# A change to a kernel

A Trainium2 kernel in raw Bass. Each change is traced through the code before it is run; then its result is given, and at the end why.

## The inputs

From the reference program:

~~~python
D_MODEL = 1024
BATCH = 1
SEQ = 512
DEPTH = 1
GRID_W = 64
CTX_LEN = 256
N_MIX_GROUPS = 4
D_GROUP = D_MODEL // N_MIX_GROUPS
D_MIX = N_MIX_GROUPS * D_GROUP
A_HEADS = 4
A_QK = 32
A_V = D_GROUP // A_HEADS
Q_BLOCK = 128
ROPE_BASE = 10000.0
B_HEADS = 4
B_DIM = D_GROUP // B_HEADS
WIN_R = 8
WIN_C = 16
POOL_SIZES = (2, 4, 8, 16)
POOL_CH = D_GROUP // len(POOL_SIZES)
HY_CH = D_GROUP
HY_ORDER = 2
HY_SHORT = 3
HY_BANDS = 16
HY_EMB = 1 + 2 * HY_BANDS
HY_HIDDEN = 64
HY_SIN_FREQ = 1.0
HY_MIN_DECAY = math.log(1e-2) / 1.5
HY_MAX_DECAY = math.log(1e-2) / 0.3
D_IN = 2 * A_HEADS * 2 * A_QK + A_HEADS * A_V + 3 * B_HEADS * B_DIM + D_GROUP + (HY_ORDER + 1) * HY_CH
N_EXPERTS = 16
N_EXPERT_GROUPS = 4
TOPK_GROUPS = 1
TOP_K = 2
D_EXPERT = 512
EPS = 1e-6
F32 = jnp.float32
ATTN_HEADS = 8
KV_HEADS = 2
Q_PER_KV = ATTN_HEADS // KV_HEADS
HEAD_DIM = 64
D_ATTN = ATTN_HEADS * HEAD_DIM
D_KV = KV_HEADS * HEAD_DIM
WINDOW = 128
BLOCK = 128
NUM_BUCKETS = 32
D_SSM = 512
def setup_inputs(seed=0):
    out = dict(first_inputs(seed))
    for name, value in second_inputs(seed + 1).items():
        if name != "x":
            out[name + "_2"] = value
    return out
def setup_inputs(seed=0):
    import zlib
    import numpy as np
    out = dict(_drawn_inputs(seed))
    spreads = {}
    factors = {'a_lambda': 8.0,
     'b_rpb': 8.0,
     'norm_gain_2': 8.0,
     'b_gate_2': 8.0,
     'attn_sink_2': 8.0,
     'rel_bias_table_2': 3.624,
     'ssm_a_re_2': 64.0,
     'ssm_a_im_2': 47.6,
     'ssm_log_dt_2': 49.744,
     'ssm_b_re_2': 64.0,
     'ssm_b_im_2': 64.0,
     'ssm_c_re_2': 64.0,
     'ssm_c_im_2': 64.0,
     'b_glu_2': 39.57}
    for name, (base, spread) in spreads.items():
        noise = np.random.default_rng([zlib.crc32(name.encode()), seed]).standard_normal(out[name].shape)
        drawn = base * np.exp(spread * noise) if base else spread * noise
        out[name] = jnp.asarray(drawn.astype(out[name].dtype))
    for name, factor in factors.items():
        out[name] = (out[name] * factor).astype(out[name].dtype)
    return out
~~~

## The kernel

This version passes the check below. Parts that the changes do not touch are left out, as marked.

~~~python
from contextlib import ExitStack
import math
import numpy as np
import concourse.bass as bass
from concourse import mybir
F32 = mybir.dt.float32
F32R = mybir.dt.float32r
ALU = mybir.AluOpType
ACT = mybir.ActivationFunctionType
AX_X = mybir.AxisListType.X
P = 128
D = 1024
KD = D // P
T = 512
C = 256
TC = T + C
QT = T // P
KT = TC // P
EPS = 1e-6
SLAB = 4096
RING = 3
# ... lines 22 to 36 left out
EXPERTS, EGROUPS, PER_GROUP = 16, 4, 4
DE = 512
PICKS = 2
OVER_MAX = (PICKS * T - 1) // P
# ... lines 41 to 75 left out
def turns(a, n):
    if a != "b":
        yield from [("s", 0, c) for c in range(2 if a == "a" else 1)]
    for i in range(n + 1):
        ahead, behind = i + 1 < n and not (a == "b" and i == 0), i >= 1
# ... lines 81 to 104 left out
        key = SECOND_CONV[turn[1]]
# ... lines 106 to 109 left out
def units_of_block_one():
# ... lines 111 to 124 left out
        u += [unit_of(a, turn) for turn in turns(a, QT * HEADS)]
        if a == "b":
            u += [((a, "ot", QT - 1), "act")]
# ... lines 128 to 134 stand in the diff
        self.at, self.released = {}, {}
        self.order = [k for k, _ in units]
        self.by = dict(units)
        assert len(self.by) == len(units)
        count = {"act": 0, "dve": 0}
        for n, (key, engine) in enumerate(units):
# ... lines 141 to 206 left out
def two_blocks(nc, xT_d, ctxT_d, slabs_d, vec_d, row_d, small_d, tab_d, bias_b_d, moe_d, g_bias_d, ssm_B_d,
               ssm_C_d, u_scr, y_scr, stream_rows, y_rows, prep_scr, gate_scr, zs_scr, out_d):
    U = Units(units_of_block_one() + units_after_moe())
    slab_at = {k: n for n, k in enumerate(SLABS)}
    with ExitStack() as ctx:
# ... lines 212 to 218 left out
        def sem(name):
            return ctx.enter_context(nc.semaphore(name))
        PS = ctx.enter_context(nc.psum_tensor("PS", [P, 2 * PSLOTS, 512], F32))
        xT = sb("xT", [P, KD, T])
        gsq, gain4, nst = sb("gsq", [P, KD, 2]), sb("gain4", [P, KD]), sb("nst", [P, 2, QT])
        hT = sb("hT", [P, KD, TC])
        ring = sb("ring", [P, RING, SLAB])
# ... lines 226 to 230 left out
        ada_sel = sb("ada_sel", [P, 2])
        gain1 = sb("gain1", [P, 8, 2])
        gain2 = sb("gain2", [P, 8])
        rstd = sb("rstd", [P, TC])
# ... lines 235 to 244 left out
        def region(start, shape):
            n = int(np.prod(shape))
            assert start + n <= arena.shape[1], (start, shape)
            names = "abcd"[:len(shape)]
            flat = arena[:, start:start + n]
            if len(shape) == 1:
                return flat
            return flat.rearrange(f"p ({' '.join(names)}) -> p {' '.join(names)}",
                                  **{c: s for c, s in zip(names, shape)})
# ... lines 254 to 298 left out
        ring_flat = ring[:].rearrange("p a b -> p (a b)")
# ... lines 300 to 306 left out
        ssm_p = rstd[:, 0:15 * 2 * GP].rearrange("p (a b) -> p a b", a=15)
# ... lines 308 to 319 left out
        gain_diag, shift_diag, shift_rows = region(4096, [KD, P]), region(5120, [KD, P]), region(6144, [D])
        rt_tab = region(26816, [P + 2 * EXPERTS + OVER_MAX + QT + P])
# ... lines 322 to 327 stand in the diff
        moe_hi = region(8192, [QT, D])
        taken = region(12288, [D])
# ... lines 330 to 335 left out
        y_tile = region(15872, [D])
# ... lines 337 to 411 left out
        def rounded(x):
            return bass.AP(twin[x.tensor.name], x.offset, x.ap)
        def as_float(x):
            return rounded(x).bitcast(F32)
        def split_weights(n):
            if n < N_GATE:
                half = gate_half(n // 2).rearrange("p (k c) -> p k c", k=KD)
# ... lines 419 to 456 left out
        s_act_read = sem("s_act_read")
# ... lines 458 to 492 left out
        s_mean = sem("s_mean")
# ... lines 494 to 498 left out
        s_o = sem("s_o")
        s_pool_d = sem("s_pool_d")
# ... lines 501 to 513 stand in the diff
        s_taken_tr = sem("s_taken_tr")
        s_taken_hi, s_taken_lo = sem("s_taken_hi"), sem("s_taken_lo")
        s_moe_hi = [sem(f"s_moe_hi{j}") for j in range(3)]
        s_moe_lo = [sem(f"s_moe_lo{j}") for j in range(3)]
# ... lines 518 to 563 left out
        s_moe_w = [sem(f"s_moe_w{j}") for j in range(3)]
# ... lines 565 to 572 left out
        def bank(key, half):
            return PS[:, 2 * U.slot(key) + half, :]
        def both(key):
            s = U.slot(key)
            return PS[:, 2 * s:2 * s + 2, :].rearrange("p a b -> p (a b)")
        def banks_free(eng, key):
            was = U.before(key)
            if was is not None:
                eng.wait_ge(s_act_read if U.by[was] == "act" else s_dve_read, U.released[was])
        def read(eng, key):
            eng.wait_ge(s_act_read if U.by[key] == "act" else s_dve_read, U.released[key])
# ... lines 584 to 597 left out
        def _(sp):
# ... lines 599 to 601 left out
            sp.dma_start(ada_sel[:], tab_d["ada_sel"]).then_inc(s_small, 16)
# ... lines 603 to 606 left out
            def load(n):
# ... lines 608 to 613 left out
                sp.dma_start(ring[:, slot, cols], slabs_d[n, :, cols]).then_inc(s_slab[slot], 16)
# ... lines 615 to 621 left out
            def load_late(key):
                n = slab_at[key]
                sp.dma_start(ring[:, SLOT_OF[n], :], slabs_d[n]).then_inc(s_slab[SLOT_OF[n]], 16)
# ... lines 625 to 631 left out
            sp.dma_start(xT[:], xT_d).then_inc(s_x, 16)
# ... lines 633 to 635 left out
            sp.dma_start(tie_t[:], tab_d["tie"]).then_inc(s_tie_in, 16)
# ... lines 637 to 650 left out
            def stack(to, of, parts):
                for h in range(2):
                    for c in range(2):
                        rows = slice(64 * h + 32 * c, 64 * h + 32 * c + 32)
                        for b in parts:
                            sp.dma_start(as_float(to[32 * b:32 * b + 32, 2 * h + c:2 * h + c + 5:4]),
                                         as_float(of[rows])).then_inc(s_stack, 16)
# ... lines 658 to 665 left out
            sp.dma_start(y_rows[P * EXPERTS:], tab_d["no_token"].broadcast_to([P * OVER_MAX, D])).then_inc(s_y_clear, 16)
# ... lines 667 to 685 left out
                sp.dma_start(y_back[q], y_scr[P * q:P * q + P].rearrange("p (a n) -> p a n", a=2)).then_inc(s_yback, 16)
            filled(sp, ("wo", 1))
            for n in range(2):
# ... lines 689 to 697 stand in the diff
                return sp.value_load(expert_i[0:1, bass.ds(j, 1)], min_val=0, max_val=EXPERTS - 1)
            def load_w1_w3(j):
                e = expert_of(j)
                sp.wait_ge(s_moe_lo[0], 2 * j)
                sp.dma_start(ring[:, 0], moe_d[bass.ds(3 * e, 1)].rearrange("a p c -> p (a c)")).then_inc(s_moe_w[0], 16)
                sp.wait_ge(s_moe_lo[1], 2 * j)
                sp.dma_start(ring[:, 1], moe_d[bass.ds(3 * e + 1, 1)].rearrange("a p c -> p (a c)")).then_inc(s_moe_w[1], 16)
            def load_w2(j):
# ... lines 706 to 712 stand in the diff
            last = expert_of(tiles - 1)
            sp.wait_ge(s_moe_lo[0], 2 * tiles)
            sp.dma_start(ring[:, 0], moe_d[bass.ds(3 * last + 2, 1)].rearrange("a p c -> p (a c)")).then_inc(s_moe_w[0], 16)
            sp.wait_ge(s_moe_lo[1], 2 * tiles)
            load(N_BEFORE_MOE)
            sp.wait_ge(s_moe_lo[2], 2 * tiles - 2)
            load(N_BEFORE_MOE + 1)
            sp.wait_ge(s_moe_lo[2], 2 * tiles)
            load(N_BEFORE_MOE + 2)
            sp.wait_ge(s_moe_y, tiles)
# ... lines 723 to 785 left out
        def _(pool):
# ... lines 787 to 805 left out
            for q in range(Q_SSM):
# ... lines 807 to 815 left out
                pool.dma_start(prep_at(q, "D"), prep_D.rearrange("p a b -> p (a b)")).then_inc(s_out_ed, 16)
            pool.wait_ge(s_qk_hi, 3)
            nc.gpsimd.tensor_tensor(rounded(q_lo_b), q_b.rearrange("p j (i c) -> p j i c", c=256), as_float(q_hi_b),
                                    ALU.subtract).then_inc(s_qk_lo, 1)
            pool.wait_ge(s_qk_hi, 4)
            nc.gpsimd.tensor_tensor(rounded(k_lo_b), k_b, as_float(k_hi_b), ALU.subtract).then_inc(s_qk_lo, 1)
# ... lines 822 to 826 left out
            for level, half in enumerate((1, 1, 2, 4)):
# ... lines 828 to 830 left out
                else:
                    a, b, lo, hi = src[:, :, lo:hi - 2 * half], src[:, :, lo + 2 * half:hi], lo + half, hi - half
# ... lines 833 to 842 left out
                pool.wait_ge(s_pool, n)
                nc.gpsimd.tensor_tensor(pool_d[rows, group, :], pool_d[rows, group, :],
# ... lines 845 to 853 stand in the diff
                pool.indirect_dma_start(out=taken, out_offset=None, in_=stream_rows,
                                        in_offset=bass.IndirectOffsetOnAxis(ap=at_, axis=0)).then_inc(s_taken, 16)
# ... lines 856 to 858 left out
            with pool.Fori(0, tiles) as j:
                pool.wait_ge(s_taken_tr, j + 1)
                pool.wait_ge(s_taken, 16 * j + 16)
                nc.gpsimd.tensor_copy(tile_i, tokens_i[:, bass.ds(j + 1, 1)]).then_inc(s_tile_i, 1)
# ... lines 863 to 865 left out
            pool.wait_ge(s_rows, 16 * tiles + 16 * QT)
            pool.sem_inc(s_pool_go, 1)
            pool.wait_ge(s_route, 2)
            for t in range(QT):
                for side, to in enumerate((moe_y, moe_hi)):
                    pool.indirect_dma_start(out=to[:, t], out_offset=None, in_=y_rows,
                                            in_offset=bass.IndirectOffsetOnAxis(ap=row_i[:, side, t:t + 1], axis=0)
# ... lines 873 to 878 left out
            def load_rotations(q):
                pool.dma_start(ssm_E.rearrange("p a b c -> p (a b c)"), prep_at(q, "E")).then_inc(s_ed, 16)
                pool.dma_start(ssm_D.rearrange("p a b -> p (a b)"), prep_at(q, "D")).then_inc(s_ed, 16)
# ... lines 882 to 912 left out
            for half in range(2):
                pool.wait_ge(s_ba, 4 * half + 4)
                gates_back(1, 4 * half)
        @block.scalar
        def _(act):
            steps = [0]
            def then(ins):
                steps[0] += 1
                ins.then_inc(s_act, 1)
                act.wait_ge(s_act, steps[0])
# ... lines 923 to 926 left out
            def ada_copy(j):
# ... lines 928 to 930 left out
                nc.scalar.activation(ada_row, bank(("ada", j), 0), ACT.Copy).then_inc(s_act_read, 1)
# ... lines 932 to 937 left out
            def root(job, x):
                act.wait_ge(s_mean, job)
                nc.scalar.activation(x, x, ACT.Sqrt).then_inc(s_root, 1)
# ... lines 941 to 945 left out
            def spectrum(f):
                filled(act, ("spec", f))
                nc.scalar.activation(spec[:, f].rearrange("p a b -> p (a b)"), both(("spec", f)),
                                     ACT.Copy).then_inc(s_act_read, 1)
# ... lines 950 to 952 left out
            for k in range(KD):
                if k % 4 == 0:
                    spectrum(k // 4)
                nc.scalar.activation(sq[:, k, 0:T], xT[:, k], ACT.Square).then_inc(s_sq, 1)
# ... lines 957 to 962 left out
            for k in range(KD):
                act.wait_ge(s_hmul, 2 * k + 2)
                nc.scalar.activation(hT[:, k, 0:T], hT[:, k, 0:T], ACT.Identity,
                                     bias=mod[:, k, 0:1]).then_inc(s_h, 1)
                nc.scalar.activation(hT[:, k, T:TC], hT[:, k, T:TC], ACT.Identity,
                                     bias=mod[:, k, 1:2]).then_inc(s_h, 1)
            def copy_unit(key, dst, src, scale=1.0):
                filled(act, key)
                nc.scalar.activation(dst, src, ACT.Copy, scale=scale).then_inc(s_act_read, 1)
# ... lines 972 to 977 left out
            nc.scalar.activation(ssm_p[:, 10], ssm_p[:, 0], ACT.Exp, scale=float(STEP)).then_inc(s_ssm_e, 1)
# ... lines 979 to 1003 left out
            for c in range(6):
                nc.scalar.activation(hy_u[:, c], hy_raw[:, c, 1:T + 1], ACT.Identity, bias=V("short_b", c, c + 1),
                                     scale=V("short_w", 6 + c, 7 + c)).then_inc(s_conv0, 1)
# ... lines 1007 to 1011 left out
            nc.scalar.activation(rounded(q_hi_a), q_a, ACT.Copy).then_inc(s_qk_hi, 1)
            act.wait_ge(s_conv, 6)
            copy_unit(("u_tr", 0), hy_tm.rearrange("p a b -> p (a b)"), both(("u_tr", 0)))
            nc.scalar.activation(rounded(k_hi_a), by_256(k_a), ACT.Copy).then_inc(s_qk_hi, 1)
            act.wait_ge(s_lam, 1)
            nc.scalar.activation(lam[:, 2:4], lam[:, 0:2], ACT.Exp).then_inc(s_lam_e, 1)
            def out_tr(a, qt):
# ... lines 1019 to 1021 left out
                nc.scalar.activation(mixT[:, first:first + 2, P * qt:P * qt + P],
                                     bank(key, 0)[:, 0:2 * P].rearrange("p (a b) -> p a b", a=2),
                                     ACT.Copy).then_inc(s_act_read, 1)
            def high_b(i):
                if i == 9:
                    act.wait_ge(s_stack, 16 * 32)
                    read(act, ("bk_ctx",))
                    nc.scalar.activation(rounded(q_hi_b), q_b.rearrange("p j (i c) -> p j i c", c=256),
                                         ACT.Copy).then_inc(s_qk_hi, 1)
                if i == 11:
                    filled(act, ("fwd", 1, QT - 1))
                    nc.scalar.activation(rounded(k_hi_b), k_b, ACT.Copy).then_inc(s_qk_hi, 1)
            n = QT * HEADS
            for a in ("a", "b"):
                base = 0 if a == "a" else 2 * n
                for turn in turns(a, n):
                    key, reader = unit_of(a, turn)
                    i = turn[-1]
                    if turn[0] == "s":
# ... lines 1041 to 1045 left out
                        nc.scalar.activation(prob_a[:, i % 2, c] if a == "a" else prob_b[i % 2], both(key)[:, 0:TC], ACT.Exp,
                                             bias=stat[:, j % 8, 0:1], scale=1.0,
                                             accum_out=stat[:, j % 8, 1:2]).then_inc(s_act_read, 1)
                    elif turn[0] == "s_b":
# ... lines 1050 to 1053 left out
                        nc.scalar.activation(prob_b[turn[1]], both(key)[:, 0:TC], ACT.Exp, bias=stat[:, j % 8, 0:1], scale=1.0,
                                             accum_out=stat[:, j % 8, 1:2]).then_inc(s_act_read, 1)
                    elif turn[0] == "t":
# ... lines 1057 to 1061 left out
                        nc.scalar.activation(probT_a if a == "a" else probT_b, both(key)[:, 0:TC], ACT.Copy).then_inc(s_act_read, 1)
                    elif turn[0] == "conv":
                        if key[0] == "u_tr":
                            copy_unit(key, hy_tm.rearrange("p a b -> p (a b)"), both(key))
# ... lines 1066 to 1068 left out
                    elif turn[0] == "ot_a":
                        filled(act, key)
                        nc.scalar.activation(mixT[:, 0:2], both(key).rearrange("p (a b) -> p a b", a=2),
                                             ACT.Copy).then_inc(s_act_read, 1)
                    elif turn[0] == "ot":
                        out_tr(a, i)
                if a == "a":
                    root(3, o_root[:])
# ... lines 1077 to 1080 left out
            for g in range(2):
                ins = nc.scalar.activation(mixT[:, 4 + g], bank(key, g), ACT.Copy, scale=V("pool_scale", g, g + 1))
            ins.then_inc(s_act_read, 1)
            act.wait_ge(s_rt_w, 2)
            for out, scale in ((shift_diag, mod[:, 24:32, 0]), (gain_diag, gain2[:])):
                for k in range(KD):
# ... lines 1087 to 1092 stand in the diff
                if again:
                    act.wait_ge((s_w1x, s_w3x, s_moe_y)[n], j)
                for c in range(2):
                    cols = slice(2048 * c, 2048 * c + 2048)
                    nc.scalar.activation(rounded(moe_w_hi[n][:, cols]), ring[:, n, cols], ACT.Copy).then_inc(s_moe_hi[n], 1)
            for k in range(KD):
                act.wait_ge(s_x1, k + 1)
                nc.scalar.activation(sq_2[:, k], xT[:, k], ACT.Square).then_inc(s_sq, 1)
# ... lines 1101 to 1108 stand in the diff
            for t in range(QT):
                copy_unit(("h_tr", t), h_rows[:, t], both(("h_tr", t)), rt_rstd[:, t:t + 1])
            act.wait_ge(s_route, 1)
            tiles = act.value_load(tiles_i[0:1, 0:1], min_val=0, max_val=OVER_MAX) + EXPERTS
            act.wait_ge(s_y_clear, 16)
            def moe_y_out(j, first=False):
# ... lines 1115 to 1119 left out
                nc.scalar.activation(y_tile, PS[:, 6:8, :].rearrange("p a b -> p (a b)"), ACT.Copy).then_inc(s_y_act, 1)
                act.wait_ge(s_y_act, j + 1)
                act.dma_start(y_rows[bass.ds(P * j, P), :], y_tile).then_inc(s_rows, 16)
            def gT_high(j):
                act.wait_ge(s_moe_gtr, j + 1)
                nc.scalar.activation(rounded(moe_gT_hi.rearrange("p a b -> p (a b)")), PS[:, 4, :],
                                     ACT.Copy).then_inc(s_moe_gT_hi, 1)
            def moe_tile(j, behind):
                act.wait_ge(s_taken_tr, j + 1)
                if behind >= 1:
# ... lines 1130 to 1136 stand in the diff
                if behind >= 1:
                    moe_high(1, j)
                act.wait_ge(s_w1x, j + 1)
# ... lines 1140 to 1145 stand in the diff
                        act.wait_ge(s_rows, 16 * QT)
                    moe_high(2, j - 1, behind >= 2)
            moe_tile(0, 0)
            moe_tile(1, 1)
            with act.Fori(2, tiles) as j:
                moe_tile(j, 2)
            act.wait_ge(s_moe_w[0], 16 * tiles + 16)
            act.wait_ge(s_w1x, tiles)
            for c in range(2):
                cols = slice(2048 * c, 2048 * c + 2048)
                nc.scalar.activation(rounded(moe_w_hi[0][:, cols]), ring[:, 0, cols], ACT.Copy).then_inc(s_moe_hi[2], 1)
            moe_y_out(tiles - 2)
            gT_high(tiles - 1)
            moe_y_out(tiles - 1)
            def in2_high(n):
# ... lines 1161 to 1165 left out
                nc.scalar.activation(rounded(in_hi[n % 3]), in2_weights(n), ACT.Copy).then_inc(s_in_hi, 1)
            for n in range(3):
                in2_high(n)
# ... lines 1169 to 1175 stand in the diff
            def in2_unit(key):
                if key[0] == "q":
                    copy_unit(key, q_g[:, 2 * key[1]:2 * key[1] + 2], two(key), B_SCALE)
                elif key[0] == "kv":
                    filled(act, key)
                    nc.scalar.activation(v_T, bank(key, 1), ACT.Copy)
                    nc.scalar.activation(k_g[:, 0], bank(key, 0), ACT.Copy)
                    nc.scalar.activation(k_g[0:64, 1], bank(key, 0)[64:128], ACT.Copy)
                    nc.scalar.activation(k_g[64:128, 1], bank(key, 0)[0:64], ACT.Copy).then_inc(s_act_read, 1)
                elif key[0] == "u":
                    copy_unit(key, u_T[:, 2 * key[1]:2 * key[1] + 2], two(key))
                    if key[1] == 0:
                        copy_unit(("v_tr",), v_g.rearrange("p a b -> p (a b)"), bank(("v_tr",), 0))
                else:
                    z = z_a if key[0] == "za" else z_s
                    filled(act, key)
                    nc.scalar.activation(z[:, 2 * key[1]:2 * key[1] + 2], two(key), ACT.Silu).then_inc(s_act_read, 1)
# ... lines 1193 to 1198 left out
            def high(n):
# ... lines 1200 to 1209 left out
                nc.scalar.activation(rounded(w_hi[:, n % 2, 0:w.shape[1]]), w, ACT.Copy).then_inc(s_w_hi, 1)
            def gate_raw(n):
# ... lines 1212 to 1215 left out
                nc.scalar.activation(gate_stage[:, c], bank(key, 0), ACT.Identity,
                                     bias=V("b_gate", KD * c + m, KD * c + m + 1)).then_inc(s_act_read, 1)
# ... lines 1218 to 1220 left out
            def z_high(c):
# ... lines 1222 to 1225 left out
                nc.scalar.activation(rounded(z_hi[c]), z_a[:, c], ACT.Copy).then_inc(s_z_hi, 1)
            def ssm_step(kind, q, j=None):
# ... lines 1228 to 1230 left out
                elif kind == "kern":
# ... lines 1232 to 1236 left out
                    ins.then_inc(s_act_read, 1)
                elif kind == "sv":
# ... lines 1239 to 1245 left out
                    ins.then_inc(s_act_read, 1)
                else:
# ... lines 1248 to 1253 left out
                    ins.then_inc(s_act_read, 1)
            unsaved = []
            for round_, turn in enumerate_rounds(n):
# ... lines 1257 to 1275 left out
                if turn[0] == "s":
# ... lines 1277 to 1281 left out
                    for c in range(2):
                        ins = nc.scalar.activation(g_prob[:, i % 2, c, 0:cols], bank(key, c)[:, 0:cols], ACT.Exp,
                                                   bias=st[:, c:c + 1], accum_out=st[:, 2 + c:3 + c])
                    ins.then_inc(s_act_read, 1)
                elif turn[0] == "t":
# ... lines 1287 to 1289 left out
                    nc.scalar.activation(g_probT[:, :, 0:cols], two(key, cols), ACT.Copy).then_inc(s_act_read, 1)
# ... lines 1291 to 1300 left out
            for j in range(2):
                key = ("glu", j)
                filled(act, key)
                for c in range(2):
                    ins = nc.scalar.activation(glu_s[:, 2 * j + c], bank(key, c), ACT.Sigmoid,
                                               bias=V("b_glu", 2 * j + c, 2 * j + c + 1))
                ins.then_inc(s_act_read, 1)
                high(N_GATE + j)
            for c in range(4):
                act.wait_ge(s_ssm_out, c + 1)
                nc.scalar.activation(rounded(u_hi[:, c]), u_y[:, c], ACT.Copy).then_inc(s_u_hi, 1)
# ... lines 1312 to 1318 left out
            def merged_high(m):
                act.wait_ge(s_merged, m + 1)
                nc.scalar.activation(rounded(merged_hi[:, m]), merged[:, m], ACT.Copy).then_inc(s_m_hi, 1)
# ... lines 1322 to 1328 left out
            for n in range(N_GATE + 10 + KD, N_SPLIT):
                high(n)
# ... lines 1331 to 1337 stand in the diff
            def then(ins):
                steps[0] += 1
                ins.then_inc(s_dve, 1)
                dve.wait_ge(s_dve, steps[0])
# ... lines 1342 to 1379 left out
            for t in range(QT):
# ... lines 1381 to 1383 left out
                nc.vector.tensor_tensor(even_odd[:, 1, t], filt[:, t, :, 0], filt[:, t, :, 1],
                                        ALU.subtract).then_inc(s_eo, 1)
# ... lines 1386 to 1393 left out
            nc.vector.tensor_scalar(fnorm[:], bank(key, 0)[:, 0:8:2], EPS, None, ALU.add).then_inc(s_dve_read, 1)
            read(dve, key)
            dve.sem_inc(s_mean, 1)
# ... lines 1397 to 1399 left out
            def norm(key, n):
# ... lines 1401 to 1404 left out
                dve.sem_inc(s_mean, 1)
            def inverse(job, x):
                dve.wait_ge(s_root, job)
                then(nc.vector.reciprocal(x, x))
# ... lines 1409 to 1412 left out
            for k in range(KD):
                nc.vector.scalar_tensor_tensor(out=hT[:, k, 0:T], in0=xT[:, k], scalar=gain1[:, k, 0:1],
                                               in1=rstd[:, 0:T], op0=ALU.mult, op1=ALU.mult).then_inc(s_hmul, 1)
                nc.vector.scalar_tensor_tensor(out=hT[:, k, T:TC], in0=hT[:, k, T:TC], scalar=gain1[:, k, 1:2],
                                               in1=rstd[:, T:TC], op0=ALU.mult, op1=ALU.mult).then_inc(s_hmul, 1)
# ... lines 1418 to 1625 left out
            def low_part(n, x, hi, lo):
                dve.wait_ge(s_qk_hi, n + 1)
                nc.vector.tensor_tensor(rounded(lo), x, as_float(hi), ALU.subtract).then_inc(s_qk_lo, 1)
# ... lines 1629 to 1675 left out
            def mean_a():
# ... lines 1677 to 1679 left out
                nc.vector.tensor_scalar(o_root[:], o_root[:], 1.0 / VD, EPS, ALU.mult, ALU.add).then_inc(s_mean, 1)
# ... lines 1681 to 1720 left out
            dve.wait_ge(s_router_in, 16)
            experts = [P, KD, EXPERTS]
# ... lines 1723 to 1728 stand in the diff
                                    ALU.mult).then_inc(s_rt_w, 1)
            def moe_low(n, j):
                for c in range(2):
                    cols = slice(2048 * c, 2048 * c + 2048)
                    dve.wait_ge(s_moe_hi[n], 2 * j + c + 1)
                    nc.vector.tensor_tensor(rounded(moe_w_lo[n][:, cols]), ring[:, n, cols], as_float(moe_w_hi[n][:, cols]),
                                            ALU.subtract).then_inc(s_moe_lo[n], 1)
            for j in range(4):
                key = ("wo", j)
                filled(dve, key)
                for c in range(2):
                    m = 2 * j + c
                    ins = nc.vector.scalar_tensor_tensor(out=xT[:, m], in0=bank(key, c), scalar=mod[:, 16 + m, 0:1],
                                                         in1=xT[:, m], op0=ALU.mult, op1=ALU.add)
                    if c:
                        ins.then_inc(s_dve_read, 1)
                        read(dve, key)
                        dve.sem_inc(s_x1, 1)
# ... lines 1747 to 1758 stand in the diff
                                    ALU.mult).then_inc(s_dve_read, 1)
            read(dve, ("rt",))
            then(nc.vector.tensor_tensor(rt_logit, rt_logit, rt_const[:, None, :].broadcast_to(by_expert), ALU.add))
# ... lines 1762 to 1767 stand in the diff
            then(nc.vector.tensor_tensor(rt_score, rt_score, rt_a[:, 0:QT, None].broadcast_to([P, QT, EXPERTS]), ALU.mult))
            then(nc.vector.tensor_tensor(rt_sel, rt_score, R("router_b")[:, None, :].broadcast_to([P, QT, EXPERTS]),
# ... lines 1770 to 1774 left out
            def rank(x, n, out):
# ... lines 1776 to 1786 left out
            rank(rt_a[:, 0:NG].rearrange("p (t g) -> p t g", t=QT), QT, rt_g.rearrange("p (t g) -> p t g", t=QT))
            then(nc.vector.tensor_scalar(rt_g, rt_g, 0.5, None, ALU.is_lt))
            rank(in_group, NG, rt_e)
# ... lines 1790 to 1856 left out
            key = ("list",)
# ... lines 1858 to 1861 left out
            moe_low(1, 0)
# ... lines 1863 to 1868 left out
            tiles = dve.value_load(tiles_i[0:1, 0:1], min_val=0, max_val=OVER_MAX) + EXPERTS
            def gT_low(j):
                dve.wait_ge(s_moe_gT_hi, j + 1)
                flat = "p a b -> p (a b)"
                nc.vector.tensor_tensor(rounded(moe_gT_lo.rearrange(flat)), PS[:, 4, :], as_float(moe_gT_hi.rearrange(flat)),
                                        ALU.subtract).then_inc(s_moe_gT_lo, 1)
            def moe_tile(j, behind):
                dve.wait_ge(s_taken_hi, j + 1)
# ... lines 1877 to 1884 stand in the diff
                dve.wait_ge(s_silu_m, j + 1)
                dve.wait_ge(s_w3x, j + 1)
                if behind >= 1:
                    dve.wait_ge(s_moe_gtr, j)
                nc.vector.tensor_tensor(moe_g, moe_s, PS[:, 1, :], ALU.mult).then_inc(s_moe_g, 1)
            nc.vector.memset(gsq[:, :, 0:1], 1.0).then_inc(s_gsq, 1)
# ... lines 1891 to 1898 stand in the diff
                nc.vector.tensor_tensor(rounded(moe_w_lo[0][:, cols]), ring[:, 0, cols], as_float(moe_w_hi[0][:, cols]),
                                        ALU.subtract).then_inc(s_moe_lo[2], 1)
            gT_low(tiles - 1)
            def in2_low(n):
# ... lines 1903 to 1906 left out
                nc.vector.tensor_tensor(rounded(w), w, as_float(in_hi[n % 3]), ALU.subtract).then_inc(s_in_lo, 1)
# ... lines 1908 to 1914 left out
            for j in range(4):
                key = ("y_tr", j)
                filled(dve, key)
                for c in range(2):
                    k = 2 * j + c
                    ins = nc.vector.scalar_tensor_tensor(out=xT[:, k], in0=bank(key, c), scalar=mod[:, 40 + k, 0:1],
                                                         in1=xT[:, k], op0=ALU.mult, op1=ALU.add)
# ... lines 1922 to 1927 left out
            for half in range(2):
                key, tiles_of = ("n3", half), slice(2 * half, 2 * half + 2)
                filled(dve, key)
                sums = PS[:, 2 * U.slot(key):2 * U.slot(key) + 2, 0:2]
                then(nc.vector.tensor_scalar(nst[:, 1, tiles_of], sums[:, :, 0], 1.0 / D, EPS, ALU.mult, ALU.add))
                nc.vector.scalar_tensor_tensor(out=nst[:, 0, tiles_of], in0=nst[:, 1, tiles_of], scalar=EPS * D,
# ... lines 1934 to 1940 stand in the diff
            dve.wait_ge(s_gsq, 3)
            filled(dve, ("n4",))
            for k in range(KD):
                ins = nc.vector.scalar_tensor_tensor(out=hT[:, k, 0:T], in0=xT[:, k], scalar=gain4[:, k:k + 1],
# ... lines 1945 to 1951 left out
            def normed_x():
                filled(dve, ("nx",))
                for k in range(KD):
                    ins = nc.vector.scalar_tensor_tensor(out=xT[:, k], in0=xT[:, k], scalar=V("final_g", k, k + 1),
# ... lines 1956 to 1960 left out
            for k in range(KD):
                dve.wait_ge(s_h_hi, k + 1)
                nc.vector.tensor_tensor(rounded(hT[:, k, 0:T]), hT[:, k, 0:T], as_float(h_hi[:, k]),
                                        ALU.subtract).then_inc(s_h_lo, 1)
# ... lines 1965 to 2060 left out
            def low(n):
                w = split_weights(n)
                dve.wait_ge(s_w_hi, n + 1)
                nc.vector.tensor_tensor(rounded(w), w, as_float(w_hi[:, n % 2, 0:w.shape[1]]), ALU.subtract).then_inc(s_w_lo, 1)
            def z_low(c):
                dve.wait_ge(s_z_hi, c + 1)
                nc.vector.tensor_tensor(rounded(z_a[:, c]), z_a[:, c], as_float(z_hi[c]), ALU.subtract).then_inc(s_z_lo, 1)
# ... lines 2068 to 2122 left out
            for c in range(4):
                dve.wait_ge(s_u_hi, c + 1)
                nc.vector.tensor_tensor(rounded(u_y[:, c]), u_y[:, c], as_float(u_hi[:, c]), ALU.subtract).then_inc(s_u_lo, 1)
# ... lines 2126 to 2132 left out
            def merged_low(m):
                dve.wait_ge(s_m_hi, m + 1)
                nc.vector.tensor_tensor(rounded(merged[:, m]), merged[:, m], as_float(merged_hi[:, m]), ALU.subtract).then_inc(s_m_lo, 1)
# ... lines 2136 to 2155 left out
            for j in range(4):
# ... lines 2157 to 2161 left out
                for c in range(2):
                    k = 2 * j + c
                    ins = nc.vector.tensor_tensor(xT[:, k], bank(key, c), xT[:, k], ALU.add)
                    if c:
                        ins.then_inc(s_dve_read, 1)
                        read(dve, key)
                        dve.sem_inc(s_x3, 1)
# ... lines 2169 to 2175 stand in the diff
        @block.tensor
        def _(pe):
            def start_unit(key):
# ... lines 2179 to 2188 left out
            def ada(j):
# ... lines 2190 to 2195 left out
                for half in range(2):
# ... lines 2197 to 2278 left out
            def tokens(name, w, col, parts=range(2)):
                for j in parts:
                    key = (name, j)
                    start_unit(key)
                    tiles = range(4 * j, min(4 * j + 4, KT))
# ... lines 2284 to 2352 left out
            def inverse(o, c):
                key = ("inv", o, c)
                start_unit(key)
                pe.wait_ge(s_spec, QT * (o + 1))
                products(bank(key, 0), [(hy_Y[:, f, cs, P * c:P * c + P], inv[:, cs, f])
                                        for cs in range(2) for f in range(QT)], last=True)
# ... lines 2359 to 2451 left out
            def route_sums(ks):
                for k in ks:
                    for n, (done, w, x) in enumerate(((s_x1, rt_w[:, k], xT[:, k]), (s_sq, ones[:, 0:32], sq_2[:, k]))):
                        pe.wait_ge(done, (2 * KD if n else 0) + k + 1)
                        ins = nc.tensor.matmul(bank(("rs",), 0)[32 * n:32 * n + 32, :], w, x, start=(k == 0), stop=(k == KD - 1))
                    if k == 0:
                        ins.then_inc(s_filled, 1)
                if k == KD - 1:
                    ins.then_inc(s_route_sums, 1)
# ... lines 2461 to 2469 stand in the diff
            start_unit(key)
            pe.wait_ge(s_diags, 1)
            flat = shift_diag.rearrange("p a b -> p (a b)")
            for half in range(2):
                products(bank(key, half), [(ones[:], flat[:, 512 * half:512 * half + 512])], last=(half == 1))
            key = ("rc",)
            start_unit(key)
            pe.wait_ge(s_rt_w, 2)
            products(bank(key, 0)[:, 0:EXPERTS], [(ones[:], rt_shift[:, k]) for k in range(KD)], last=True)
            w_out(1)
            start_unit(("rs",))
# ... lines 2481 to 2483 left out
            w_out(3)
            route_sums((4, 5, 6, 7))
# ... lines 2486 to 2496 stand in the diff
            pe.wait_ge(s_picked, 1)
            pe.wait_ge(s_route_in, 16)
            blocks = pick_pad.rearrange("p a b -> p (a b)")
# ... lines 2500 to 2505 stand in the diff
            products(bank(key, 0)[:, 0:LIST], [(hot_slot[:, n], hot_tile[:, n]) for n in range(PICKS * QT)], last=True)
            read(pe, key)
            read(pe, ("h_tr", QT - 1))
            pe.wait_ge(s_route, 1)
            tiles = pe.value_load(tiles_i[0:1, 0:1], min_val=0, max_val=OVER_MAX) + EXPERTS
# ... lines 2511 to 2523 left out
            def expert_in(n, j, w, w_hi_):
                for k in range(KD):
                    if k % 4 == 0:
                        pe.wait_ge(s_moe_lo[n], 2 * j + k // 4 + 1)
# ... lines 2528 to 2534 left out
            def expert_out(j, behind, w2=w2, w2_hi=w2_hi):
# ... lines 2536 to 2538 left out
                for k in range(DE // P):
                    if k % 2 == 0:
                        pe.wait_ge(s_moe_lo[2], 2 * j + k // 2 + 1)
# ... lines 2542 to 2546 left out
            def moe_tile(j, behind):
                pe.wait_ge(s_taken_lo, j + 1)
                if behind >= 1:
                    pe.wait_ge(s_silu_m, j)
                expert_in(0, j, w1, w1_hi).then_inc(s_w1x, 1)
                if behind >= 1:
                    transpose_g(j - 1)
                pe.wait_ge(s_taken, 16 * j + 32)
                transpose_taken()
                if behind >= 1:
                    pe.wait_ge(s_moe_g, j)
                expert_in(1, j, w3, w3_hi).then_inc(s_w3x, 1)
                if behind >= 1:
                    expert_out(j - 1, behind >= 2)
            pe.wait_ge(s_taken, 16)
# ... lines 2562 to 2569 left out
            pe.wait_ge(s_y_act, tiles)
# ... lines 2571 to 2789 left out
def shape_tables():
# ... lines 2791 to 2822 left out
    ada_sel = (p[:, None] % 32 == np.arange(2)).astype(np.float64)
# ... lines 2824 to 2880 left out
def rows_of(a):
    parts = {"lambda": a["a_lambda"], "subln": a["a_subln_g"], "router_b": a["router_b"], "sink": a["attn_sink_2"],
             "f_b3": a["hy_f_b3"]}
    flat = np.concatenate([parts[k].reshape(-1) for k in ROW])
    return np.broadcast_to(flat, (P, NROW)).copy()
# ... lines 2886 to 2890 left out
    key = np.arange(GRID_W)
# ... lines 2892 to 2943 left out
~~~

## The check

Each version is built for the chip and then run in the instruction-level simulator with its race detector on. The run must end, and the outputs must be finite and agree with the reference within bounds. A version can fail by a data race, a semaphore race, a deadlock, NaN or inf, wrong values, a read of memory that it has not written, or a refusal by the build. The simulator fills memory that was never written with NaN and refuses most reads of bytes that still belong to an earlier tile.

## Change 1, to the kernel above

~~~diff
--- before.py
+++ after.py
@@ -128,7 +128,7 @@
     u += [(("pm",), "act")]
     u += [(("wo", 0), "dve"), (("sr",), "act"), (("rc",), "act"), (("wo", 1), "dve")]
     u += [(("rs",), "act"), (("wo", 2), "dve"), (("wo", 3), "dve"), (("rt",), "dve")]
-    u += [(("h_tr", t), "act") for t in range(QT)] + [(("rank",), "dve"), (("list",), "dve")]
+    u += [(("h_tr", t), "act") for t in range(QT - 1)] + [(("rank",), "dve"), (("h_tr", QT - 1), "act"), (("list",), "dve")]
     return u
 class Units:
     def __init__(self, units):
@@ -322,6 +322,7 @@
         rt_sums, rt_w, rt_shift = region(27115, [T]), region(27627, [KD, 32]), region(27883, [KD, EXPERTS])
         rt_logit, rt_const, rt_rstd = region(28011, [QT, EXPERTS]), region(28075, [EXPERTS]), region(28091, [QT])
         sq_2 = region(R_HY, [KD, T])
+        shift_hi_lo, root_hi_lo, eps_t = region(5120, [D]), region(22096, [T]), region(28095, [1])
         hot_tile, hot_slot = region(14848, [PICKS * QT, LIST]), region(15872, [PICKS * QT, P])
         h_rows = region(0, [QT, D])
         moe_y = region(0, [QT, D])
@@ -501,13 +502,14 @@
         s_x1 = sem("s_x1")
         s_tie_in = sem("s_tie_in")
         s_exp_r = sem("s_exp_r")
-        s_rt_w, s_diags, s_rstd_r, s_logit, s_h_rows, s_route_sums = (sem(x) for x in ("s_rt_w", "s_diags", "s_rstd_r", "s_logit", "s_h_rows", "s_route_sums"))
+        s_rt_w, s_diags, s_rstd_r, s_logit, s_rt_x, s_route_sums = (sem(x) for x in ("s_rt_w", "s_diags", "s_rstd_r", "s_logit", "s_rt_x", "s_route_sums"))
         s_route_in = sem("s_route_in")
         s_y_clear = sem("s_y_clear")
         s_pool_go = sem("s_pool_go")
         s_picked = sem("s_picked")
         s_route = sem("s_route")
         s_hot = sem("s_hot")
+        s_shift, s_root_lo = sem("s_shift"), sem("s_root_lo")
         s_list = sem("s_list")
         s_tile_i = sem("s_tile_i")
         s_taken = sem("s_taken")
@@ -689,9 +691,8 @@
                 sp.dma_start(ring[:, n], moe_d[n]).then_inc(s_moe_w[n], 16)
             sp.dma_start(rt_tab, tab_d["route"]).then_inc(s_route_in, 16)
             for t in range(QT):
-                sp.wait_ge(s_h_rows, t + 1)
+                read(sp, ("h_tr", t))
                 sp.dma_start(stream_rows[P * t:P * t + P], h_rows[:, t]).then_inc(s_rows, 16)
-            sp.dma_start(ring[:, 2], moe_d[2]).then_inc(s_moe_w[2], 16)
             sp.wait_ge(s_route, 1)
             tiles = sp.value_load(tiles_i[0:1, 0:1], min_val=0, max_val=OVER_MAX) + EXPERTS
             def expert_of(j):
@@ -706,7 +707,12 @@
                 e = expert_of(j)
                 sp.wait_ge(s_moe_lo[2], 2 * j)
                 sp.dma_start(ring[:, 2], moe_d[bass.ds(3 * e + 2, 1)].rearrange("a p c -> p (a c)")).then_inc(s_moe_w[2], 16)
-            load_w1_w3(1)
+            sp.wait_ge(s_taken, 16)
+            e_1 = expert_of(1)
+            sp.dma_start(ring[:, 0], moe_d[bass.ds(3 * e_1, 1)].rearrange("a p c -> p (a c)")).then_inc(s_moe_w[0], 16)
+            sp.dma_start(ring[:, 2], moe_d[2]).then_inc(s_moe_w[2], 16)
+            sp.wait_ge(s_moe_lo[1], 2)
+            sp.dma_start(ring[:, 1], moe_d[bass.ds(3 * e_1 + 1, 1)].rearrange("a p c -> p (a c)")).then_inc(s_moe_w[1], 16)
             with sp.Fori(2, tiles) as j:
                 load_w1_w3(j)
                 load_w2(j - 1)
@@ -845,9 +851,6 @@
                                         pool_u[rows, group, POOL_PAD:POOL_PAD + T], ALU.subtract).then_inc(s_pool_d, 1)
                 pool.wait_ge(s_pool_d, level + 1)
                 src = dst
-            for t in range(QT):
-                read(pool, ("h_tr", t))
-                nc.gpsimd.tensor_tensor(h_rows[:, t], h_rows[:, t], shift_rows, ALU.add).then_inc(s_h_rows, 1)
             pool.wait_ge(s_route, 1)
             tiles = pool.value_load(tiles_i[0:1, 0:1], min_val=0, max_val=OVER_MAX) + EXPERTS
             def take(at_):
@@ -1087,6 +1090,8 @@
                     ins = nc.scalar.activation(out[:, k], ident[:], ACT.Copy, scale=scale[:, k:k + 1])
                 ins.then_inc(s_diags, 1)
             copy_unit(("sr",), shift_rows, both(("sr",)))
+            read(act, ("sr",))
+            nc.scalar.activation(rounded(shift_hi_lo), shift_rows, ACT.Copy, scale=ada_sel[:, 0:1]).then_inc(s_shift, 1)
             copy_unit(("rc",), rt_const, bank(("rc",), 0)[:, 0:EXPERTS])
             def moe_high(n, j, again=True):
                 act.wait_ge(s_moe_w[n], 16 * j + 16)
@@ -1101,8 +1106,11 @@
                 if k in (3, 5):
                     moe_high((k - 3) // 2, 0, False)
             act.wait_ge(s_route_sums, 1)
-            copy_unit(("rs",), rt_sums[0:64], bank(("rs",), 0)[0:64])
-            root(4, rt_rstd)
+            nc.scalar.activation(rt_sums[32:64], bank(("rs",), 0)[32:64], ACT.Sqrt, scale=1.0 / D,
+                                 bias=eps_t[32:64]).then_inc(s_act_read, 1)
+            read(act, ("rs",))
+            for n in range(2):
+                nc.scalar.activation(rounded(root_hi_lo[32 * n:32 * n + 32]), rt_sums[32:64], ACT.Copy).then_inc(s_shift, 1)
             act.wait_ge(s_logit, 1)
             nc.scalar.activation(rt_score, rt_score, ACT.Exp).then_inc(s_exp_r, 1)
             act.wait_ge(s_rstd_r, 1)
@@ -1130,7 +1138,7 @@
                     act.wait_ge(s_w3x, j)
                 nc.scalar.activation(rounded(taken_hi.rearrange("p a b -> p (a b)")),
                                      PS[:, 2:4, :].rearrange("p a b -> p (a b)"), ACT.Copy).then_inc(s_taken_hi, 1)
-                if behind >= 1:
+                if behind >= 2:
                     moe_high(0, j)
                 if behind >= 2:
                     moe_y_out(j - 2)
@@ -1140,6 +1148,8 @@
                 if behind >= 1:
                     act.wait_ge(s_moe_g, j)
                 nc.scalar.activation(moe_s, PS[:, 0, :], ACT.Silu).then_inc(s_silu_m, 1)
+                if behind == 0:
+                    moe_high(0, j + 1)
                 if behind >= 1:
                     gT_high(j - 1)
                     if behind == 1:
@@ -1169,7 +1179,7 @@
             for k in range(KD):
                 act.wait_ge(s_x2, k + 1)
                 nc.scalar.activation(sq[:, k, 0:T], xT[:, k], ACT.Square).then_inc(s_sq, 1)
-            root(5, nst[:])
+            root(4, nst[:])
             for k in range(KD):
                 act.wait_ge(s_h2, k + 1)
                 nc.scalar.activation(rounded(h_hi[:, k]), hT[:, k, 0:T], ACT.Copy).then_inc(s_h_hi, 1)
@@ -1331,7 +1341,7 @@
             for k in range(KD):
                 act.wait_ge(s_x3, k + 1)
                 nc.scalar.activation(sq2[:, k], xT[:, k], ACT.Square).then_inc(s_sq, 1)
-            root(6, rstd[:, 0:T])
+            root(5, rstd[:, 0:T])
         @block.vector
         def _(dve):
             steps = [0]
@@ -1723,6 +1733,7 @@
             dve.wait_ge(s_pool_d, 4)
             then(nc.vector.memset(rt_w, 0.0))
             then(nc.vector.memset(pick_pad, 0.0))
+            then(nc.vector.memset(eps_t, EPS))
             nc.vector.tensor_tensor(rt_w[:, :, 0:EXPERTS], router_w[:], gain2[:, :, None].broadcast_to(experts),
                                     ALU.mult).then_inc(s_rt_w, 1)
             nc.vector.tensor_tensor(rt_shift, router_w[:], mod[:, 24:32, 0:1].broadcast_to(experts),
@@ -1747,12 +1758,16 @@
                     else:
                         ins.then_inc(s_x1, 1)
                 if j == 2:
+                    dve.wait_ge(s_shift, 1)
+                    nc.vector.tensor_tensor(rounded(shift_hi_lo[32:33]), shift_rows[32:33], as_float(shift_hi_lo[32:33]),
+                                            ALU.subtract).then_inc(s_root_lo, 1)
                     moe_low(0, 0)
+            dve.wait_ge(s_route_sums, 1)
+            nc.vector.tensor_copy(rt_sums[0:32], bank(("rs",), 0)[0:32]).then_inc(s_rt_x, 1)
+            dve.wait_ge(s_tie_in, 16)
             filled(dve, ("rt",))
             sums = bank(("rt",), 0)[:, 0:64 * QT].rearrange("p (t c) -> p t c", c=64)
-            nc.vector.tensor_scalar(rt_rstd, sums[:, :, 32], 1.0 / D, EPS, ALU.mult, ALU.add).then_inc(s_mean, 1)
-            dve.wait_ge(s_tie_in, 16)
-            inverse(4, rt_rstd)
+            then(nc.vector.reciprocal(rt_rstd, sums[:, :, 32]))
             dve.sem_inc(s_rstd_r, 1)
             by_expert = [P, QT, EXPERTS]
             nc.vector.tensor_tensor(rt_logit, sums[:, :, 0:EXPERTS], rt_rstd[:, :, None].broadcast_to(by_expert),
@@ -1762,6 +1777,9 @@
             then(nc.vector.tensor_reduce(rt_a[:, 0:QT], rt_logit, AX_X, ALU.max))
             nc.vector.tensor_tensor(rt_score, rt_logit, rt_a[:, 0:QT, None].broadcast_to(by_expert),
                                     ALU.subtract).then_inc(s_logit, 1)
+            dve.wait_ge(s_shift, 3)
+            nc.vector.tensor_tensor(rounded(root_hi_lo[64:96]), rt_sums[32:64], as_float(root_hi_lo[32:64]),
+                                    ALU.subtract).then_inc(s_root_lo, 1)
             dve.wait_ge(s_exp_r, 1)
             then(nc.vector.tensor_reduce(rt_a[:, 0:QT], rt_score, AX_X, ALU.add))
             then(nc.vector.reciprocal(rt_a[:, 0:QT], rt_a[:, 0:QT]))
@@ -1877,8 +1895,11 @@
                 flat = "p a b -> p (a b)"
                 nc.vector.tensor_tensor(rounded(taken_lo.rearrange(flat)), PS[:, 2:4, :].rearrange(flat),
                                         as_float(taken_hi.rearrange(flat)), ALU.subtract).then_inc(s_taken_lo, 1)
+                if behind == 0:
+                    moe_low(0, j + 1)
+                if behind >= 2:
+                    moe_low(0, j)
                 if behind >= 1:
-                    moe_low(0, j)
                     moe_low(1, j)
                     gT_low(j - 1)
                     moe_low(2, j - 1)
@@ -1891,8 +1912,9 @@
             nc.vector.tensor_tensor(gsq[:, :, 1], V("final_g"), V("final_g"), ALU.mult).then_inc(s_gsq, 1)
             nc.vector.tensor_tensor(gain4[:], V("final_g"), V("norm_gain"), ALU.mult).then_inc(s_gsq, 1)
             moe_tile(0, 0)
-            with dve.Fori(1, tiles) as j:
-                moe_tile(j, 1)
+            moe_tile(1, 1)
+            with dve.Fori(2, tiles) as j:
+                moe_tile(j, 2)
             for c in range(2):
                 cols = slice(2048 * c, 2048 * c + 2048)
                 dve.wait_ge(s_moe_hi[2], 2 * (tiles - 1) + c + 1)
@@ -1934,7 +1956,7 @@
                                                in1=sums[:, :, 1], op0=ALU.mult, op1=ALU.add).then_inc(s_dve_read, 1)
                 read(dve, key)
             nc.vector.tensor_scalar(nst[:, 0], nst[:, 0], 1.0 / D, None, ALU.mult).then_inc(s_mean, 1)
-            inverse(5, nst[:])
+            inverse(4, nst[:])
             for n in range(2):
                 nc.vector.tensor_tensor(diag[:, n], ident[:, None, :].broadcast_to([P, QT, P]),
                                         nst[:, n, :, None].broadcast_to([P, QT, P]), ALU.mult).then_inc(s_diag, 1)
@@ -2169,7 +2191,7 @@
                     else:
                         ins.then_inc(s_x3, 1)
             norm(("n5",), T)
-            inverse(6, rstd[:, 0:T])
+            inverse(5, rstd[:, 0:T])
             for k in range(KD):
                 nc.vector.scalar_tensor_tensor(out=hT[:, k, 0:T], in0=xT[:, k], scalar=V("final_gain", k, k + 1),
                                                in1=rstd[:, 0:T], op0=ALU.mult, op1=ALU.mult).then_inc(s_final, 1)
@@ -2461,9 +2483,12 @@
             def rows_of(t):
                 key = ("h_tr", t)
                 start_unit(key)
-                for k in range(KD):
-                    ins = nc.tensor.matmul(both(key)[:, P * k:P * k + P], xT[:, k, P * t:P * t + P], gain_diag[:, k],
-                                           start=True, stop=True)
+                for half in range(2):
+                    nc.tensor.matmul(bank(key, half), rounded(root_hi_lo[0:96, P * t:P * t + P]),
+                                     rounded(shift_hi_lo[0:96, 512 * half:512 * half + 512]), start=True, stop=False)
+                    for k in range(4 * half, 4 * half + 4):
+                        ins = nc.tensor.matmul(both(key)[:, P * k:P * k + P], xT[:, k, P * t:P * t + P], gain_diag[:, k],
+                                               start=False, stop=(k % 4 == 3))
                 ins.then_inc(s_filled, 1)
             w_out(0)
             key = ("sr",)
@@ -2486,11 +2511,13 @@
             key = ("rt",)
             start_unit(key)
             read(pe, ("rs",))
+            pe.wait_ge(s_rt_x, 1)
             for t in range(QT):
                 ins = nc.tensor.transpose(bank(key, 0)[:, 64 * t:64 * t + 64], rt_sums[0:64, P * t:P * t + P], ident[0:64, 0:64])
             ins.then_inc(s_filled, 1)
             pe.wait_ge(s_diags, 2)
-            for t in range(QT):
+            pe.wait_ge(s_root_lo, 2)
+            for t in range(QT - 1):
                 rows_of(t)
             key = ("rank",)
             start_unit(key)
@@ -2500,6 +2527,7 @@
             window_at = lambda b: blocks[:, EXPERTS * b:EXPERTS * (b + QT + 1)]
             products(bank(key, 0)[:, 0:(QT + 1) * EXPERTS],
                      [(rt_tab[:, 0:P], window_at(QT))] + [(ones[:], window_at(b)) for b in reversed(range(QT))], last=True)
+            rows_of(QT - 1)
             key = ("list",)
             start_unit(key)
             pe.wait_ge(s_hot, 1)
~~~

### Trace

1. Hunks in order.
- Units: `("h_tr", 3)` moves behind `("rank",)`.
- Regions: `shift_hi_lo` 5120..6144, `root_hi_lo` 22096..22608, `eps_t` 28095..28096.
- Semaphores: `s_h_rows` goes; `s_rt_x`, `s_shift`, `s_root_lo` come.
- SP: row stores wait on `read(sp, ("h_tr", t))`; the `ring[:, 2]` load moves after `s_taken` 16; `load_w1_w3(1)` is opened up and loses its `s_moe_lo[0]` wait.
- Pool: the addition of `shift_rows` goes.
- ACT: rounded shift; Sqrt from bank `rs`; two rounded root copies; `root(4, rt_rstd)` goes; `moe_high(0, 1)` moves into tile 0; jobs 5, 6 become 4, 5.
- DVE: `eps_t`, two low parts, a copy of `rs` rows 0:32, a reciprocal for `rt_rstd`, `moe_low(0, 1)` in tile 0, tile 1 peeled, jobs renumbered.
- PE: `rows_of` gains a K=96 matmul per bank; waits on `s_rt_x` 1 and `s_root_lo` 2; `rows_of(3)` comes after rank.

2. Arithmetic. `ada_sel` column 0 is 1 where p % 32 == 0, so `shift_hi_lo` holds hi(shift) in rows 0, 32, 64, 96 and zero elsewhere. DVE rewrites row 32 with shift − hi. `root_hi_lo` rows 0:32 and 32:64 hold hi(root), rows 64:96 root − hi. Over K=96 the sum is hi·hi + root_hi·shift_lo + root_lo·shift_hi. ACT scales the unit by `rt_rstd[:, t:t + 1]`, giving x·gain·rstd + shift, with root·rstd = 1. That replaces the Pool add.

3. Is root right? `route_sums` puts the sum of squares in rows 32:64 through `ones[:, 0:32]`. Sqrt with scale 1/D and bias EPS gives the root; transposed, column 32 is the root, and `reciprocal(rt_rstd, sums[:, :, 32])` is rstd. The router columns 0:16 come from rows 0:32, copied by DVE.

4. Written bits. Per half, `start=True` on 512 columns clears the bank's bits and sets them on all its columns. Four 128-column matmuls with `start=False` then add. Each half is its own bank, so half 1's start does not clear half 0. The stop flag has no hardware effect by the Trainium skill's PSUM page.

5. Operand legality. DVE `root_hi_lo[64:96]` takes both SBUF inputs from partition 32; the row-32 subtraction takes both from 32. Both satisfy the same-start rule. ACT may shift partitions, as the `k_g` copies already do. Sqrt reads PSUM 32:64 with `eps_t[32:64]`. All operands of the rounded matmul were written through `rounded(...)`.

6. Does anything read unwritten bytes? `shift_hi_lo` is written on all 128 partitions; `root_hi_lo[0:96]` is filled by two ACT writes and one DVE write. `eps_t` is memset under `then`, before `s_rt_w`; PE waits `s_rt_w` 2 and later raises `s_route_sums`, on which ACT waits before Sqrt. `ada_sel` is a dedicated tensor loaded at the start; its earlier waits are omitted.

7. Overlaps. `shift_hi_lo` lies exactly on `shift_diag`. PE reads that for `("sr",)`, and ACT's `copy_unit` waits `filled` before the new write. `rt_tab` has 128+32+7+4+128 = 299 columns, ending at 27115; the chain then reaches 28011+64+16+4 = 28095, so `eps_t` starts just past `rt_rstd`. The arena's size, `R_HY` and the owners near 22096 are omitted, so no fault can be read there.

8. Shift ordering. ACT waits `read(act, ("sr",))` before the hi write, then raises `s_shift` to 1. DVE waits 1 and rewrites row 32. ACT's root copies raise it to 2 and 3; DVE waits 3, then raises `s_root_lo` to 2. PE waits 2 before `rows_of(0)`. Increments come from one engine each.

9. Bank `rs` has two readers, ACT on rows 32:64 and DVE on rows 0:32. Is that a bank conflict? Different quadrants of one bank may be accessed together, as the Trainium skill's PSUM page states. The unit's release counts only ACT, so could PE overwrite before DVE reads? PE waits `s_rt_x` 1 before the rt transposes, and only wo2 and wo3 start between. Four slots in turn keep those off `rs`; the allocation itself is omitted. The transposes also find both parts of `rt_sums` complete through `read(pe, ("rs",))` and `s_rt_x`.

10. Unit order. PE fills rt, h0, h1, h2, rank, h3, list, matching the list. ACT releases h0..h3 in order; DVE releases rt, rank, list. Could h3 behind `s_picked` lock? DVE needs `s_exp_r`, which ACT raises before its h copies, so picking proceeds while ACT waits for h3. PE still waits for list and h3 before the expert tiles, so earlier h units are released too.

11. SP stores. `read(sp, ("h_tr", t))` proves the ACT write landed. The removed Pool block held those waits and the add; nothing printed afterwards needs `s_h_rows`. Pool's wait before its first gather is omitted, but it never hung on `s_h_rows` in a printed line.

12. SP overwrites `ring[:, 0]` without `s_moe_lo[0]` ≥ 2. Is the old reader finished? DVE's `moe_low(0, 0)` runs at j == 2, long before routing. It waits `s_moe_hi[0]`, so ACT's reads are done. Many later DVE operations under `then` are waited on before routing ends; `s_route` then gates Pool, whose gather raises `s_taken` to 16. With VectorE a strict FIFO and those drained intermediates, the read has ended. `s_taken` 16 cannot mix two gathers, since the loop waits `s_taken` 16 before its next one.

13. Tile 0. PE `expert_in(0, 0)` raises `s_w1x` to 1; ACT runs Silu, then `moe_high(0, 1)`, needing `s_moe_w[0]` 32 and `s_w1x` 1. SP has issued that load after `s_taken` 16 alone. DVE, after `taken_lo`, waits `s_moe_hi[0]` 3 and 4 and raises `s_moe_lo[0]` to 4. It then waits `s_silu_m` 1 and `s_w3x` 1; PE's w3 pass needs `s_moe_lo[1]` 2, raised before. No cycle.

14. Tile 1. ACT and DVE skip weight 0; PE waits `s_moe_lo[0]` 3 and 4, present. `moe_high(1, 1)` needs `s_moe_w[1]` 32, loaded after `s_moe_lo[1]` 2. The w2 load now precedes that wait and feeds `moe_high(2, 0)`.

15. Tile 2: SP waits `s_moe_lo[0]` 4, then `s_moe_w[0]` reaches 48, which `moe_high(0, 2)` wants; DVE's behind = 2 runs `moe_low(0, 2)`. At the last tile totals are 2·tiles, as the tail waits. At least 16 tiles exist, so peeling two is safe.

16. Job numbers. With the router's mean and root both removed, `s_mean` and `s_root` reach 4 at `nst` and 5 at `n5`, matching both sides.

17. The riskiest new access is the unguarded `ring[:, 0]` load, closed by `sp.wait_ge(s_taken, 16)` through `s_route`; next is the DVE read of `rs`, closed by `pe.wait_ge(s_rt_x, 1)`. Remaining doubt lies in omitted region addresses. The forecast is a pass.

Verdict before the run: it passes the check (chance of passing: 82 in 100).

### Result

The version passed the check. It also gave the right result on a Trainium2 chip.

## Why change 1 passed

A near version deadlocked:

~~~text
DeadlockException: Deadlock detected!
simulate(): machine quiescent with 15 timeline(s) still parked — deadlock:
  The program has branches, so an instruction said to be still to come may never run.
  Core 0: ACT is stuck at I-1967 (Activation, kernel.py:943): s_mean (Sem139) is 5 and must be >= 6. Everything found on this core that adds to it has run; DVE I-4348
~~~

From that version to this one:

~~~diff
--- before.py
+++ after.py
@@ -1342,5 +1342,5 @@
                 act.wait_ge(s_x3, k + 1)
                 nc.scalar.activation(sq2[:, k], xT[:, k], ACT.Square).then_inc(s_sq, 1)
-            root(6, rstd[:, 0:T])
+            root(5, rstd[:, 0:T])
         @block.vector
         def _(dve):
@@ -2192,5 +2192,5 @@
                         ins.then_inc(s_x3, 1)
             norm(("n5",), T)
-            inverse(6, rstd[:, 0:T])
+            inverse(5, rstd[:, 0:T])
             for k in range(KD):
                 nc.vector.scalar_tensor_tensor(out=hT[:, k, 0:T], in0=xT[:, k], scalar=V("final_gain", k, k + 1),
~~~

Dropping the router's mean-and-root pair shifts every later job number on two engines. `root(job, x)` waits `act.wait_ge(s_mean, job)`, and `inverse(job, x)` waits `dve.wait_ge(s_root, job)`. Each semaphore rises by 1 per job, so job numbers must equal the running count.

In the older kernel the router was job 4, `nst` 5 and the final norm 6. The change removes the router's `.then_inc(s_mean, 1)` and `root(4, rt_rstd)`, since ACT now takes the root straight from bank `rs`. The counts therefore end at 4 for `nst` and 5 for `norm(("n5",), T)`. `root(5, rstd[:, 0:T])` and `inverse(5, rstd[:, 0:T])` match that.

The near version differs only in these two calls, which kept 6. Its message names ACT with `s_mean (Sem139) is 5 and must be >= 6` and says everything found on the core that adds to it has run. That agrees with the count: the fifth increment is the last. DVE's `inverse(6, ...)` needs a sixth `s_root`, and the parked `root(6, ...)` would give only the fifth. Correcting only one of the two calls was not run.

The rule comes from the code and the message: a wait threshold above the total of its increments can never be met. The chip run of the passing version was right; the near version was not run on a chip.

The trace in hindsight. The forecast was right. Step 16 decided the place the near version broke: it counted `s_mean` and `s_root` to 4 at `nst` and 5 at `n5`. Steps 8 and 13 close their orderings with printed lines; steps 9 and 12 do so only in part, since the slot allocation and the line that raises `s_route` are omitted. Recounted: 299 columns of `rt_tab`, 28095 for `eps_t`, `s_moe_lo[0]` 4 after tile 0's work, `s_moe_w[0]` 48 for tile 2. Steps 7 and 9 left the arena's other owners and the slot allocation to omitted lines; the simulator pass finds no clash there in this run. Step 17 ranked the `ring[:, 0]` load as riskiest, while the near version shows the renumbering breaking.

To carry over. When a change removes one producer from a counted semaphore chain, recount every later threshold on both engines that use the chain, down to the last one in the kernel.
